# A change to a kernel

A Trainium2 kernel in raw Bass for eight cores. Each change is traced through the code before it is run; then its result is given, and at the end why.

## The inputs

From the reference program:

~~~python
D_MODEL = 1024
BATCH = 8
SEQ = 2048
DEPTH = 2
HEAD_DIM = 64
SWA_Q_HEADS = 8
SWA_KV_HEADS = 2
SWA_WINDOW = 128
MOBA_HEADS = 8
MOBA_BLOCK = 256
MOBA_TOPK = 3
MOBA_Q_CHUNK = 32
D_FF = 4 * D_MODEL
ROPE_THETA = 10000.0
NORM_EPS = 1e-6
NEG_INF = -1e30
SWA_Q_W = SWA_Q_HEADS * HEAD_DIM
SWA_KV_W = SWA_KV_HEADS * HEAD_DIM
MOBA_W = MOBA_HEADS * HEAD_DIM
IN_SPLITS = [SWA_Q_W, SWA_KV_W, SWA_KV_W, MOBA_W, MOBA_W, MOBA_W, D_MODEL, D_MODEL]
IN_W = int(sum(IN_SPLITS))
IN_OFFSETS = [int(o) for o in np.cumsum(IN_SPLITS)[:-1]]
_gather_bh = jax.vmap(jax.vmap(_take_blocks))
def setup_inputs(seed: int = 0) -> dict:
    key = jax.random.key(seed)
    ks = jax.random.split(key, 20)
    f32 = jnp.float32
    def nrm(k, shape, scale):
        return jax.random.normal(k, shape, f32) * scale
    x = jax.random.normal(ks[0], (BATCH, SEQ, D_MODEL), f32)
    c = jax.random.normal(ks[1], (BATCH, D_MODEL), f32)
    offs = jax.random.randint(ks[2], (BATCH, 1), 0, 1024, dtype=jnp.int32)
    positions = (jnp.arange(SEQ, dtype=jnp.int32)[None, :] + offs).astype(jnp.int32)
    return {
        "x": x,
        "c": c,
        "positions": positions,
        "rms_mix": 1.0 + nrm(ks[3], (DEPTH, D_MODEL), 0.05),
        "rms_mlp": 1.0 + nrm(ks[4], (DEPTH, D_MODEL), 0.05),
        "w_ada": nrm(ks[5], (DEPTH, D_MODEL, 6 * D_MODEL), 0.5 * D_MODEL ** -0.5),
        "b_ada": nrm(ks[6], (DEPTH, 6 * D_MODEL), 0.02),
        "w_in": nrm(ks[7], (DEPTH, D_MODEL, IN_W), D_MODEL ** -0.5),
        "q_norm_swa": 1.0 + nrm(ks[8], (DEPTH, HEAD_DIM), 0.05),
        "k_norm_swa": 1.0 + nrm(ks[9], (DEPTH, HEAD_DIM), 0.05),
        "q_norm_moba": 1.0 + nrm(ks[10], (DEPTH, HEAD_DIM), 0.05),
        "k_norm_moba": 1.0 + nrm(ks[11], (DEPTH, HEAD_DIM), 0.05),
        "swa_sinks": nrm(ks[12], (DEPTH, SWA_Q_HEADS), 0.5),
        "w_o_swa": nrm(ks[13], (DEPTH, SWA_Q_W, D_MODEL), SWA_Q_W ** -0.5),
        "w_o_moba": nrm(ks[14], (DEPTH, MOBA_W, D_MODEL), MOBA_W ** -0.5),
        "w_out": nrm(ks[15], (DEPTH, D_MODEL, D_MODEL), D_MODEL ** -0.5),
        "w_up": nrm(ks[16], (DEPTH, D_MODEL, D_FF), D_MODEL ** -0.5),
        "w_down": nrm(ks[17], (DEPTH, D_FF, D_MODEL), D_FF ** -0.5),
    }
~~~

## The kernel

This version passes the check below. Parts that the changes do not touch are left out, as marked.

~~~python
import numpy as np
from contextlib import ExitStack
import concourse.bass as bass
import concourse.mybir as mybir
from concourse.bass_utils import run_bass_kernel_spmd
F32 = mybir.dt.float32
BF16 = mybir.dt.bfloat16
I32 = mybir.dt.int32
AF = mybir.ActivationFunctionType
ALU = mybir.AluOpType
AX = mybir.AxisListType
D = 1024
SEQ = 2048
NT = 16
NS = 4
DFF = 4096
INW = 4352
EPS = 1e-6
# ... lines 19 to 23 left out
class Sched:
    def __init__(self):
        self.ops = []
# ... lines 27 to 30 left out
    def add(self, alts, reads=(), writes=(), dma_key=None, nbytes=0, tab=None):
# ... lines 32 to 59 left out
        self.ops.append(dict(alts=alts, eng=alts[0][0], fn=alts[0][1], dur=alts[0][2], deps=deps,
                             dma_key=dma_key, nbytes=nbytes, signal=False, vt=self.vt, tab=tab, tiles=tiles))
        return idx
    def window(self, first, t0, t1, last=None):
        ops = self.ops[first:last]
        total = sum(o['dur'] for o in ops) or 1.0
        acc = 0.0
        for o in ops:
            o['vt'] = t0 + (t1 - t0) * acc / total
            acc += o['dur']
    def schedule(self):
        ops = self.ops
# ... lines 72 to 106 left out
        SEM = 0.08
# ... lines 108 to 131 left out
        order = []
        for _ in range(n):
# ... lines 134 to 186 left out
            for j in succ[i]:
                left[j] -= 1
                pe_pe = e == 'pe' and ops[j]['eng'] == 'pe' and len(ops[j]['alts']) == 1
                rt = free[e] if pe_pe else done + SEM
# ... lines 191 to 203 left out
        self.ops = new
        self.last_writer = {k: pos[w] for k, w in self.last_writer.items()}
    def emit(self, nc, stack, final_wait_keys=()):
        ops = self.ops
# ... lines 208 to 230 left out
        sems = {e: stack.enter_context(nc.semaphore('s_' + e)) for e in ENGS if cnt[e] > 0}
        dsems = {k: stack.enter_context(nc.semaphore('d_%s' % k)) for k in dcnt}
# ... lines 233 to 236 left out
        for i, op in enumerate(ops):
# ... lines 238 to 250 left out
            for k, (v, d) in sorted(need.items(), key=lambda x: -x[1][1]):
                if kn.get(k, 0) >= v:
                    continue
                waits.append((k, v))
# ... lines 255 to 262 left out
        def run(engname, eng):
            for i in per_eng[engname]:
                op = ops[i]
                for (kind, name), v in op['waits']:
                    eng.wait_ge(dsems[name] if kind == 'd' else sems[name], v)
# ... lines 268 to 289 left out
class Tile:
# ... lines 291 to 294 left out
        self.more = more
        self.line = line
# ... lines 297 to 305 left out
    def view(self, shape, dt=F32, bank=0):
        return View(self, bank * 2048, tuple(shape), dt)
class Arena:
# ... lines 309 to 315 left out
    def view(self, off, shape, dt):
        return View(self, off, tuple(shape), dt)
class View:
    def __init__(self, arena, off, shape, dt, p0=0, p1=128, idx=None, bc=None):
        self.arena, self.off, self.shape, self.dt = arena, off, shape, dt
# ... lines 321 to 323 left out
    def __getitem__(self, key):
        if not isinstance(key, tuple):
            key = (key,)
# ... lines 327 to 352 left out
    def ap(self):
        esz = DSIZE[self.dt]
        n = int(np.prod(self.shape))
        e0 = (self.arena.base + self.off) // esz
        base = self.arena.t[self.dt][self.p0:self.p1, e0:e0 + n]
        if len(self.shape) > 1:
            names = ' '.join('d%d' % i for i in range(len(self.shape)))
            kw = {'d%d' % i: self.shape[i] for i in range(1, len(self.shape))}
            base = base.rearrange('p (%s) -> p %s' % (names, names), **kw)
        return base[(slice(None),) + tuple(self.idx)]
    @property
    def keys(self):
# ... lines 365 to 386 left out
        if self.p1 > 64:
            halves.append(1)
        return [(self.arena.name, gi, h) for gi in grains for h in halves]
class Raw:
    def __init__(self, ap, keys=()):
        self.ap = ap
        self.keys = list(keys)
TABS = {AF.Ln: 'ln', AF.Tanh: 'tanh', AF.Silu: 'silu', AF.Sin: 'sin'}
def _bc(v, where, n):
    a = v.ap
    dims = [list(x) for x in a.ap]
# ... lines 398 to 404 stand in the diff
            cb[m + 32, 128 + m] = -1.0
        else:
# ... lines 407 to 422 stand in the diff
KV = 131072
TR = 172032
SB_BYTES = 212736
def build_program(L=2):
    nc = bass.Bass("TRN2", target_bir_lowering=False)
    x_d = nc.dram_tensor("x", [SEQ, D], F32, kind="ExternalInput").ap()
    out_d = nc.dram_tensor("out", [SEQ, D], F32, kind="ExternalOutput").ap()
    pos_d = nc.dram_tensor("pos", [SEQ], I32, kind="ExternalInput").ap()
# ... lines 431 to 438 stand in the diff
    w_ob_d = nc.dram_tensor("w_o_moba", [L, 512, D], F32, kind="ExternalInput").ap()
# ... lines 440 to 463 stand in the diff
            return sb(XS0 + s * 16384 + 8192, (8, 512), BF16)
# ... lines 465 to 477 stand in the diff
        cin = sb(VB + 2064, (8,), F32)
        esink = sb(VB + 2112, (16,), F32)
        kmean = sb(VB + 2304, (4, 8), F32)
        kmpad = sb(VB + 2432, (4, 64), BF16)
# ... lines 482 to 508 stand in the diff
        rot = {}
        def nxt(name, lst):
            i = rot.get(name, 0)
            rot[name] = i + 1
            return lst[i % len(lst)]
        def fsize(v):
            a = v.ap
            n = 1
            for x in a.ap[1:] if hasattr(a, 'ap') else a.shape[1:]:
                n *= x[1] if hasattr(x, '__len__') else x
            return n
        def mms(items, after=()):
            r, w = list(after), []
            dur = 0.0
            parts = []
            for n_, (out, lhsT, rhs, start, stop) in enumerate(items):
                r += list(lhsT.keys) + list(rhs.keys)
                if not start:
                    r += list(out.keys)
                w += list(out.keys)
                nfree = fsize(rhs)
                dur += max(nfree / 2400.0, 0.05) + 0.004 if n_ == 0 else 0.03
                parts.append((out, lhsT, rhs, start, stop))
            def fn(e, parts=parts):
                ins = None
                for o, l_, rr, a, b in parts:
                    ins = e.matmul(o.ap, l_.ap, rr.ap, start=a, stop=b)
                return ins
            S.add([('pe', fn, dur)], r, w)
# ... lines 538 to 545 stand in the diff
            if eng == 'dve':
                return 0.155 + n / 960.0 / fast
            return 0.25 + n * (0.0022 if two else 0.00155)
        def act(out, in_, func, bias=None, scale=1.0):
            r = list(in_.keys)
            kw = {'scale': scale}
            d = cost('act', fsize(in_))
            if bias is not None:
                r += list(bias.keys)
                kw['bias'] = bias.ap
                d += 0.09
            S.add([('act', lambda e, o=out, i=in_: e.activation(out=o.ap, in_=i.ap, func=func, **kw), d)],
                  r, out.keys, tab=TABS.get(func))
        def tt(out, in0, in1, op, engs=('dve',), fast=1):
            def fn(e, o=out, a=in0, b=in1):
                return e.tensor_tensor(out=o.ap, in0=a.ap, in1=b.ap, op=op)
            n = fsize(out)
            S.add([(g, fn, cost(g, n, True, fast)) for g in engs], list(in0.keys) + list(in1.keys), out.keys)
        def ts(out, in0, s1, s2, op0, op1=None, engs=('dve',), fast=1):
            r = list(in0.keys)
            a1, a2 = s1, s2
            if isinstance(s1, (View, Raw)):
                r += list(s1.keys)
                a1 = s1.ap
            if isinstance(s2, (View, Raw)):
                r += list(s2.keys)
                a2 = s2.ap
            def fn(e, o=out, a=in0):
                if op1 is None:
                    return e.tensor_scalar(out=o.ap, in0=a.ap, scalar1=a1, scalar2=None, op0=op0)
                return e.tensor_scalar(out=o.ap, in0=a.ap, scalar1=a1, scalar2=a2, op0=op0, op1=op1)
            S.add([(g, fn, cost(g, fsize(out), False, fast)) for g in engs], r, out.keys)
        def stt(out, in0, sc, in1, op0, op1):
            r = list(in0.keys) + list(in1.keys)
            a = sc
            if isinstance(sc, (View, Raw)):
                r += list(sc.keys)
                a = sc.ap
            S.add([('dve', lambda e, o=out, x=in0, y=in1: e.scalar_tensor_tensor(
                out=o.ap, in0=x.ap, scalar=a, in1=y.ap, op0=op0, op1=op1), cost('dve', fsize(out)) + 0.05)], r, out.keys)
        def cp(out, in_, engs=('dve',), fast=1):
            alts = []
            n = fsize(out)
            for g in engs:
                if g == 'act':
                    alts.append((g, lambda e, o=out, i=in_: e.copy(out=o.ap, in_=i.ap), cost(g, n)))
                else:
                    alts.append((g, lambda e, o=out, i=in_: e.tensor_copy(out=o.ap, in_=i.ap), cost(g, n, False, fast)))
            S.add(alts, in_.keys, out.keys)
# ... lines 595 to 600 left out
        def dma(out, in_, eng='sp', key=None, after=()):
            n = 128 * 4 * fsize(out if isinstance(out, View) else in_)
            if key is None:
                dmac[eng] += 1
                key = '%s%d' % (eng, dmac[eng] % 28)
            S.add([(eng, lambda e, o=out.ap, i=in_.ap: e.dma_start(out=o, in_=i), 0.45 if eng == 'sp' else 1.0)],
                  list(in_.keys) + list(after), out.keys, dma_key=key, nbytes=n)
        def wdma(dst, src2d):
            dma(dst, Raw(src2d.rearrange("(kc p) c -> p kc c", p=128)), 'pool')
        ALL = [(b,) for b in range(8)]
        pool_banks = [ALL]
# ... lines 612 to 623 stand in the diff
            cp(esk[g * 64:(g + 1) * 64], SBV.view(esink.off, (L, 2, 4), F32)[g * 64:(g + 1) * 64, :, g])
        memset(kmpad, 0.0)
        def modv(l):
            return vec(l, 272, 48)
        def A1(l):
            return vec(l, 464, 8)
        def A2(l):
            return vec(l, 496, 8)
        def GAIN(l, i):
            return vec(l, 64 + i, 1) if False else sb(VB + l * 1024 + (64 + i) * 4, (1,), F32)
        def ada_group(l, g, wA):
            c0 = g * 2
            dma(wA, Raw(w_ada_d[l, :, c0 * 128:(c0 + 2) * 128].rearrange("(kc p) c -> p kc c", p=128)), 'pool')
            pm = ps((2,), more=True, line='ada')
            for j in range(2):
                for k in range(8):
                    mm(pm[:, j:j + 1], wA[:, k, j * 128:(j + 1) * 128], silc[:, k:k + 1], k == 0, k == 7)
            tt(modv(l)[:, c0:c0 + 2], pm, vec(l, 16, 48) if False else sb(VB + l * 1024 + (16 + c0) * 4, (2,), F32),
               ALU.add)
        def ada_fin(l, part):
            mv = modv(l)
            if part == 0:
# ... lines 646 to 652 stand in the diff
                     qa=sb(RW + 16384, (8, 512), BF16), qb=sb(RW + 24576, (8, 512), BF16), kva=wkva)
            wdma(w['kva'], w_in_d[l, :, 512:768])
            wdma(w['kb'], w_in_d[l, :, 1280:1792])
            wdma(w['vb'], w_in_d[l, :, 1792:2304])
            return w
        def load_wq(l, w, t):
            at(t)
            nat = sb(KV + 32768, (8, 512), BF16)
            wdma(nat, w_in_d[l, :, 0:512])
            n5 = sb(KV + 32768, (8, 2, 4, 64), BF16)
            q5 = sb(RW + 16384, (8, 4, 2, 64), BF16)
# ... lines 664 to 691 stand in the diff
            TWO_PI = float(2 * np.pi)
            cp(x, posi[:, s])
            ts(x, x, invf, None, ALU.mult)
            ts(C, x, 1.0 / TWO_PI, None, ALU.mult)
            cp(Ci, C)
            cp(C, Ci)
            stt(A_, C, -C1, x, ALU.mult, ALU.add)
            stt(A_, C, -C2, A_, ALU.mult, ALU.add)
            ts(C, A_, float(np.pi), None, ALU.is_gt)
            stt(A_, C, -TWO_PI, A_, ALU.mult, ALU.add)
# ... lines 702 to 706 left out
            return cs
        def keep_table(s, cs, after=()):
            dma(Raw(cs_d[s], ['cs%d' % s]), cs.arena.view(cs.off, (1024,), F32), 'sp', after=after)
        at(-96.0)
        load_pos(0)
        for t in range(4):
            at(-90.0 + t)
            load_x(t)
        at(-95.0)
# ... lines 716 to 722 stand in the diff
        for k in range(8):
            for j in range(16):
                mm(pm0[:, j:j + 1], first[k][:, j * 128:(j + 1) * 128], silc[:, k:k + 1], k == 0 and j == 0, k == 7 and j == 15)
        tt(modv(0)[:, 0:16], pm0, sb(VB + 16 * 4, (16,), F32), ALU.add)
        ada_fin(0, 0)
# ... lines 728 to 730 left out
        tabs += [rope_table(s) for s in range(2, 4)]
        gates = [first[5].keys, W1['kb'].keys, W1['vb'].keys]
        for t in range(4, NT):
            at(-60.0 + t)
            load_x(t, gates[t // 4 - 1])
        load_wq(0, W1, 4.0)
# ... lines 737 to 795 stand in the diff
            pin = ps((512,), more=True, line='qk')
            for k in range(8):
                mm(pin, wcols(k), h[:, k], k == 0, k == 7)
            act(sq_, pin, AF.Square)
            pm = ps((512,))
            mm(pm, Bones, sq_, True, True)
            act(r_, pm, AF.Ln, bias=epsc)
            act(r_, r_, AF.Exp, scale=-0.5)
            stt(xn_, pin, gain, r_, ALU.mult, ALU.mult)
            pr = ps((512,))
            mm(pr, Rt, xn_, True, True)
# ... lines 807 to 819 stand in the diff
            tsl = slice(tq * 128, (tq + 1) * 128)
            pva = ps((128,), more=True, line='v')
            for k in range(8):
                mm(pva, h[:, k, tsl], w['kva'][:, k, 128:256], k == 0, k == 7)
            cp(vst[:, c, 0:128], pva, engs=('act', 'dve'))
            pvb = ps((512,), more=True, line='v')
            for k in range(8):
# ... lines 827 to 834 stand in the diff
                v_block(s, p, w)
                qk_item(lambda k, p=p: w['kb'][:, k, p * 128:(p + 1) * 128], s, GAIN(l, 3), kbT[:, p, sl], cs)
            for b in range(2 * s, 2 * s + 2):
                if b > 6:
                    continue
                reduce(kmean[:, :, b:b + 1], kbT[:, :, b * 256:(b + 1) * 256])
                for p in range(4):
                    for hf in range(2):
                        h = 2 * p + hf
# ... lines 844 to 850 stand in the diff
            for p in range(4):
                qk_item(lambda k, p=p: w['qb'][:, k, p * 128:(p + 1) * 128], s, GAIN(l, 2), A[:, 4 + p], cs)
        def gate_bias(s):
            A = ATs(s)
            bt = biasT[s % 2]
            for tq in range(4):
                qsl = slice(tq * 128, (tq + 1) * 128)
                nb = (s * 4 + tq) // 2
                pgt = tile(SC1, line='sc')
                pg = pgt.view((64,))
# ... lines 861 to 873 left out
                pt = ps((128,), BF16, SC1, line='sc')
# ... lines 875 to 879 left out
        def att_stage(l, s):
# ... lines 881 to 888 left out
            for tq in range(4):
# ... lines 890 to 893 left out
                pn, pd = tn.view((512,)), td.view((512,))
                for ci, c in enumerate(chunks):
                    ts_ = tile(SC2, line='sc')
                    sc = ts_.view((2, 4, 128))
# ... lines 898 to 905 left out
                dn = nxt('den', den)
# ... lines 907 to 911 left out
            for p in range(4):
                nch = 4 * s + 4
                pn, pd = ps((512,), F32, [(4,)], line='num'), ps((512,), F32, [(5,)], line='den')
                for j in range(nch):
                    cl = j - 4 * s
                    q0 = max(cl, 0) * 128
                    sc = ps((2, 512), F32, SC2, line='sc')
# ... lines 919 to 936 left out
                dn = nxt('den', den)
# ... lines 938 to 956 left out
        def c_mix(s, w, mx):
            A, h = ATs(s), hTs(s)
            for j in range(8):
                q, jc = j // 4, (j % 4) * 128
                for gi, (wo, a0) in enumerate((('oa', 0), ('ob', 4))):
                    p1 = ps((512,), more=True, line='c')
                    for k in range(8):
                        mm(p1, w['g'][gi * 2 + q][:, k, jc:jc + 128], h[:, k], k == 0, k == 7)
                    act(ctmp[gi], p1, AF.Tanh, scale=0.5)
                    p3 = ps((512,), line='c')
                    for k in range(4):
# ... lines 968 to 985 stand in the diff
            up = [sb(bo + q * 8192, (8, 512), BF16) for q in range(2)]
            dn = [sb(bo + 16384 + q * 8192, (8, 512), BF16) for q in range(2)]
            for q in range(2):
                wdma(up[q], w_up_d[l, :, g * 1024 + q * 512:g * 1024 + (q + 1) * 512])
            for q in range(2):
                wdma(dn[q], w_dn_d[l, g * 1024:(g + 1) * 1024, q * 512:(q + 1) * 512])
            return up, dn
        def h2(s):
            return sb(KV + s * 8192, (8, 512), BF16)
        def mlp_up(s, up, u):
            for f in range(8):
# ... lines 997 to 1046 stand in the diff
            for s in range(NS):
# ... lines 1048 to 1053 stand in the diff
            c_t = [(165, 240), (240, 320), (320, 400), (400, 428)]
            def c_window(fn, t0, t1, *args):
                i0 = len(S.ops)
                fn(*args)
                S.window(i0, T + t0, T + t1)
            for s in range(NS):
                i0 = len(S.ops)
                att_stage(l, s)
                S.window(i0, T + at_t[s][0], T + at_t[s][1])
                if s > 0:
# ... lines 1064 to 1079 stand in the diff
                if g < 3:
                    MN = load_mlp(l, g + 1, T - 40.0)
                elif l + 1 < L:
                    W1 = load_w1(l + 1, T - 40.0)
                    load_wq(l + 1, W1, T - 40.0)
                for s in range(NS):
                    i0 = len(S.ops)
                    u = ubuf[un % 2]
                    un += 1
# ... lines 1089 to 1112 stand in the diff
                    MW = MN
        S.schedule()
        S.emit(nc, st, final_wait_keys=outkeys)
    nc._plan = S
# ... lines 1117 to 1122 left out
def _in_maps(x, c, positions, rms_mix, rms_mlp, b_ada, q_norm_swa, k_norm_swa, q_norm_moba, k_norm_moba,
             swa_sinks, weights):
    cb, cf = _host_consts()
    L = 2
    vecs = np.zeros((128, L * 68), np.float32)
    pidx = np.arange(128) % 64
    for l in range(L):
        o = l * 68
        vecs[:, o + 0:o + 8] = rms_mix[l].reshape(8, 128).T
        vecs[:, o + 8:o + 16] = rms_mlp[l].reshape(8, 128).T
        vecs[:, o + 16:o + 64] = b_ada[l].reshape(48, 128).T
        vecs[:, o + 64] = q_norm_swa[l][pidx]
        vecs[:, o + 65] = k_norm_swa[l][pidx]
        vecs[:, o + 66] = q_norm_moba[l][pidx]
        vecs[:, o + 67] = k_norm_moba[l][pidx]
    maps = []
# ... lines 1139 to 1145 stand in the diff
def kernel(x, c, positions, rms_mix, rms_mlp, w_ada, b_ada, w_in, q_norm_swa, k_norm_swa,
           q_norm_moba, k_norm_moba, swa_sinks, w_o_swa, w_o_moba, w_out, w_up, w_down):
    f = lambda a: np.ascontiguousarray(np.asarray(a, dtype=np.float32))
    x = f(x)
    weights = dict(w_ada=f(w_ada), w_in=f(w_in), w_o_swa=f(w_o_swa), w_o_moba=f(w_o_moba),
                   w_out=f(w_out), w_up=f(w_up), w_down=f(w_down))
    args = (f(c), np.asarray(positions), f(rms_mix), f(rms_mlp), f(b_ada), f(q_norm_swa), f(k_norm_swa),
            f(q_norm_moba), f(k_norm_moba), f(swa_sinks), weights)
    n = x.shape[0]
# ... lines 1155 to 1157 left out
~~~

## The check

Each version is built for the chip and then run in the instruction-level simulator with its race detector on. The run must end, and the outputs must be finite and agree with the reference within bounds. A version can fail by a data race, a semaphore race, a deadlock, NaN or inf, wrong values, a read of memory that it has not written, or a refusal by the build. The simulator fills memory that was never written with NaN and refuses most reads of bytes that still belong to an earlier tile.

## Change 1, to the kernel above

~~~diff
--- before.py
+++ after.py
@@ -398,7 +398,7 @@
     dims.insert(where, [0, n])
     return Raw(bass.AP(a.tensor, a.offset, dims), v.keys)
 def _host_consts():
-    cb = np.zeros((128, 768), np.float32)
+    cb = np.zeros((128, 640), np.float32)
     cb[:, 0:128] = np.eye(128, dtype=np.float32)
     for m in range(128):
         if m % 64 < 32:
@@ -407,16 +407,14 @@
             cb[m - 32, 128 + m] = 1.0
     cb[0:64, 256:320] = 1.0 / 64
     cb[64:128, 320:384] = 1.0 / 64
-    cb[:, 384:512] = 1.0 / 1024
     kk = np.arange(128)[:, None]
     qq = np.arange(128)[None, :]
-    cb[:, 512:640] = np.where(kk <= qq, 1.0, 0.0)
-    cb[:, 640:768] = np.where(kk > qq, 1.0, 0.0)
-    cf = np.zeros((128, 136), np.float32)
-    cf[:, 0:128] = np.eye(128, dtype=np.float32)
+    cb[:, 384:512] = np.where(kk <= qq, 1.0, 0.0)
+    cb[:, 512:640] = np.where(kk > qq, 1.0, 0.0)
+    cf = np.zeros((128, 8), np.float32)
     p = np.arange(128)
-    cf[:, 128] = (10000.0 ** (-((p % 32).astype(np.float32)) / 32.0)).astype(np.float32)
-    cf[:, 129] = EPS
+    cf[:, 0] = (10000.0 ** (-((p % 32).astype(np.float32)) / 32.0)).astype(np.float32)
+    cf[:, 1] = EPS
     return cb, cf
 XS0 = 0
 RW = 65536
@@ -431,8 +429,9 @@
     cT_d = nc.dram_tensor("cT", [128, 8], F32, kind="ExternalInput").ap()
     vec_d = nc.dram_tensor("vecs", [128, L * 68], F32, kind="ExternalInput").ap()
     sink_d = nc.dram_tensor("sinks", [L, 8], F32, kind="ExternalInput").ap()
-    cb_d = nc.dram_tensor("cb", [128, 768], F32, kind="ExternalInput").ap()
-    cf_d = nc.dram_tensor("cf", [128, 136], F32, kind="ExternalInput").ap()
+    cb_d = nc.dram_tensor("cb", [128, 640], F32, kind="ExternalInput").ap()
+    cf_d = nc.dram_tensor("cf", [128, 8], F32, kind="ExternalInput").ap()
+    b_ada_d = nc.dram_tensor("b_ada", [L, 6 * D], F32, kind="ExternalInput").ap()
     w_ada_d = nc.dram_tensor("w_ada", [L, D, 6 * D], F32, kind="ExternalInput").ap()
     w_in_d = nc.dram_tensor("w_in", [L, D, INW], F32, kind="ExternalInput").ap()
     w_oa_d = nc.dram_tensor("w_o_swa", [L, 512, D], F32, kind="ExternalInput").ap()
@@ -440,24 +439,24 @@
     w_out_d = nc.dram_tensor("w_out", [L, D, D], F32, kind="ExternalInput").ap()
     w_up_d = nc.dram_tensor("w_up", [L, D, DFF], F32, kind="ExternalInput").ap()
     w_dn_d = nc.dram_tensor("w_down", [L, DFF, D], F32, kind="ExternalInput").ap()
-    xsp_d = [[nc.dram_tensor("xsp%d_%d" % (l, s), [128, 8, 512], F32, kind="Internal").ap() for s in range(NS)]
-             for l in range(L)]
+    xsp_d = [nc.dram_tensor("xsp%d" % s, [128, 4, D], F32, kind="Internal").ap() for s in range(NS)]
     cs_d = [nc.dram_tensor("cs%d" % s, [128, 1024], F32, kind="Internal").ap() for s in range(NS)]
     S = Sched()
     with ExitStack() as st:
+        T0 = TR + 5376
         sbt = st.enter_context(nc.sbuf_tensor("SB", [128, SB_BYTES // 2], BF16))
         SBA = Arena('SB', sbt, 256)
         SBV = Arena('SBV', sbt, 8)
         PSA = Arena('PS', st.enter_context(nc.psum_tensor("PS", [128, 4096], F32)), 2048)
         def sb(off, shape, dt):
-            return (SBV if TR <= off < TR + 6144 else SBA).view(off, shape, dt)
+            return (SBV if TR <= off < T0 else SBA).view(off, shape, dt)
         lines = {}
         def tile(allow=None, more=False, line=None):
             return Tile(PSA, allow or pool_banks[0], more, lines.setdefault(line, [1]) if line else None)
         def ps(shape, dt=F32, allow=None, more=False, line=None):
             return tile(allow, more, line).view(shape, dt)
         def xslot(s):
-            return sb(XS0 + s * 16384, (8, 512), F32)
+            return sb(XS0 + s * 16384, (4, 1024), F32)
         def ATs(s):
             return sb(XS0 + s * 16384, (8, 512), BF16)
         def hTs(s):
@@ -465,13 +464,11 @@
         identb = sb(TR, (128,), BF16)
         Rt = sb(TR + 256, (128,), BF16)
         Bones = sb(TR + 512, (128,), BF16)
-        Oones = sb(TR + 768, (128,), BF16)
-        mL = sb(TR + 1024, (128,), BF16)
-        mU = sb(TR + 1280, (128,), BF16)
-        identf = sb(TR + 1536, (128,), F32)
-        invf = sb(TR + 2048, (1,), F32)
-        epsc = sb(TR + 2052, (1,), F32)
-        VB = TR + 2304
+        mL = sb(TR + 768, (128,), BF16)
+        mU = sb(TR + 1024, (128,), BF16)
+        invf = sb(TR + 1280, (1,), F32)
+        epsc = sb(TR + 1284, (1,), F32)
+        VB = TR + 1312
         def vec(l, off, n):
             return sb(VB + l * 1024 + off, (n,), F32)
         silc = sb(VB + 2048, (8,), BF16)
@@ -482,27 +479,29 @@
         gsb = sb(VB + 2944, (8, 8), F32)
         biasq = sb(VB + 3200, (2, 8, 8), BF16)
         rkf = sb(VB + 3456, (56,), F32)
-        T0 = TR + 6144
+        ones64 = sb(VB + 3680, (64,), BF16)
+        sums = [sb(VB + 3808 + i * 32, (4,), F32) for i in range(3)]
+        roots = [sb(VB + 3808 + i * 32 + 16, (4,), F32) for i in range(3)]
         Pb = [sb(T0 + i * 2048, (2, 512), BF16) for i in range(4)]
-        nm_r, nm_t = sb(T0 + 30464, (512,), F32), sb(T0 + 32512, (512,), F32)
-        nrm_rs = [sb(T0 + o, (512,), F32) for o in (0, 8192, 10240)]
-        nrm_t = [sb(T0 + 2048 + i * 2048, (512,), F32) for i in range(2)]
-        sqs = [sb(T0 + 6144 + i * 2048, (512,), F32) for i in range(3)]
+        xnb = [sb(T0 + 8192 + i * 2048, (1024,), BF16) for i in range(4)]
         den = [sb(T0 + 8192 + i * 2048, (512,), F32) for i in range(2)]
         biasT = [sb(T0 + 12288 + i * 1024, (512,), BF16) for i in range(2)]
-        ones64 = sb(T0 + 14336, (64,), BF16)
         esk = sb(VB + 2176, (L, 4), F32)
-        cmpo = T0 + 16384
-        mixs = [sb(T0 + 18176, (8, 512), BF16), sb(T0, (8, 512), BF16)]
-        ctmp = [sb(T0 + 26368 + i * 2048, (512,), F32) for i in range(2)]
-        wkva = sb(T0 + 30464, (8, 256), BF16)
-        ubuf = [sb(T0 + 12288 + i * 8192, (8, 512), BF16) for i in range(2)]
+        cmpo = T0 + 14336
+        mixs = [sb(T0 + 18432, (8, 512), BF16), sb(T0, (8, 512), BF16)]
+        ctmp = [sb(T0 + 26624 + i * 2048, (512,), F32) for i in range(2)]
+        gt1 = sb(T0 + 30720, (1024,), F32)
+        gt2 = sb(T0 + 26624, (1024,), F32)
+        wkva = sb(T0 + 30720, (8, 256), BF16)
+        ubuf = mixs
+        ytmp = [[sb(T0 + 16384, (512,), F32)], [sb(T0 + o, (512,), F32) for o in (16384, 30720, 32768)],
+                [sb(T0 + 8192 + i * 2048, (512,), F32) for i in range(4)]]
         qkset = []
         for i in range(4):
             o = RW + 32768 + i * 6144
             qkset.append((sb(o, (512,), BF16), sb(o + 1024, (512,), BF16), sb(o + 2048, (512,), F32),
                           sb(o + 4096, (512,), F32)))
-        csb = [sb(RW + 57344 + i * 4096, (2, 512), F32) for i in range(2)]
+        csb = [sb((RW + 57344 if i < 2 else T0 + 18432) + i % 2 * 4096, (2, 512), F32) for i in range(4)]
         kaT = sb(KV + 16384, (SEQ,), BF16)
         kbT = sb(KV, (4, SEQ), BF16)
         vst = sb(KV + 20480, (16, 640), BF16)
@@ -538,8 +537,8 @@
         def mm(out, lhsT, rhs, start, stop):
             mms([(out, lhsT, rhs, start, stop)])
         def tr(out, in_, ident):
-            S.add([('pe', lambda e, o=out, i=in_, d=ident: e.transpose(o.ap, i.ap, d.ap),
-                    0.235 if in_.dt == F32 else 0.1)], list(in_.keys) + list(ident.keys), out.keys)
+            S.add([('pe', lambda e, o=out, i=in_, d=ident: e.transpose(o.ap, i.ap, d.ap), 0.064)],
+                  list(in_.keys) + list(ident.keys), out.keys)
         def cost(eng, n, two=False, fast=1):
             if eng == 'act':
                 return 0.175 + n * 0.000833
@@ -612,12 +611,12 @@
         def at(t):
             S.vt = t
         at(-100.0)
-        dma(sb(TR + 1536, (136,), F32), Raw(cf_d), 'sp')
+        dma(sb(TR + 1280, (8,), F32), Raw(cf_d), 'sp')
         dma(cin, Raw(cT_d), 'sp')
         for l in range(L):
             dma(vec(l, 0, 68), Raw(vec_d[:, l * 68:(l + 1) * 68]), 'sp')
         dma(esink, Raw(sink_d.rearrange("l h -> (l h)").partition_broadcast(128)), 'sp')
-        dma(sb(TR, (768,), BF16), Raw(cb_d), 'pool')
+        dma(sb(TR, (640,), BF16), Raw(cb_d), 'pool')
         act(silc, cin, AF.Silu)
         act(esink, esink, AF.Exp)
         for g in range(2):
@@ -646,7 +645,20 @@
                 stt(A1(l), mv[:, 8:16], 1.0, sb(VB + l * 1024, (8,), F32), ALU.add, ALU.mult)
             else:
                 stt(A2(l), mv[:, 32:40], 1.0, sb(VB + l * 1024 + 32, (8,), F32), ALU.add, ALU.mult)
-                ts(mv[:, 16:24], mv[:, 16:24], 0.5, None, ALU.mult)
+        def ada_gate(l, c0, gt, bufs, half):
+            dma(gt, Raw(b_ada_d[l, c0:c0 + 1024].partition_broadcast(128)), 'sp')
+            for q in range(4):
+                wA = bufs[q % len(bufs)]
+                cols = slice(c0 + q * 256, c0 + (q + 1) * 256)
+                dma(wA, Raw(w_ada_d[l, :, cols].rearrange("(kc p) c -> p kc c", p=128)), 'pool')
+                pm = ps((256,), more=True, line='ada')
+                for k in range(8):
+                    sc = silc[:, k:k + 1]
+                    mm(pm, Raw(sc.ap.to_broadcast([128, 128]), sc.keys), wA[:, k], k == 0, k == 7)
+                g = gt[:, q * 256:(q + 1) * 256]
+                tt(g, pm, g, ALU.add)
+                if half:
+                    ts(g, g, 0.5, None, ALU.mult, engs=('dve', 'pool'), fast=2)
         def load_w1(l, t):
             at(t)
             w = dict(kb=sb(RW, (8, 512), BF16), vb=sb(RW + 8192, (8, 512), BF16),
@@ -664,28 +676,20 @@
             for g in range(2):
                 cp(q5[:, :, :, g], n5[:, :, g], engs=('dve', 'pool'), fast=4)
             wdma(w['qb'], w_in_d[l, :, 768:1280])
-        adab = [sb(T0 + 18176 + i * 4096, (8, 256), BF16) for i in range(3)]
-        xin = [sb((XS0 + 3 * 16384 if i < 4 else RW) + i * 4096, (8, 128), F32) for i in range(8)]
+        adab = [sb(T0 + i * 4096, (8, 256), BF16) for i in range(2)]
         def load_x(t, after=()):
-            xi = xin[t % 8]
-            dma(xi, Raw(x_d[t * 128:(t + 1) * 128, :].rearrange("p (a b) -> p a b", b=128)), 'sp', after=after)
             s, tq = t // 4, t % 4
-            xs = xslot(s)
-            for hb in range(2):
-                pv = ps((4, 128))
-                for kk in range(4):
-                    tr(pv[:, kk], xi[:, hb * 4 + kk], identf)
-                cp(xs[:, hb * 4:hb * 4 + 4, tq * 128:(tq + 1) * 128], pv, engs=('act', 'dve'))
-        posi = sb(XS0 + 2 * 16384, (4, 512), I32)
+            dma(xslot(s)[:, tq], Raw(x_d[t * 128:(t + 1) * 128, :]), 'sp', after=after)
+        posi = sb(RW + 16384, (4, 512), I32)
         def load_pos(h):
             n = slice(h * 1024, (h + 1) * 1024)
             dma(posi[:, 2 * h:2 * h + 2], Raw(pos_d[n].partition_broadcast(128).rearrange("p (a b) -> p a b", b=512)),
                 'sp')
         def rope_table(s):
-            P0 = KV + 32768 if s % 2 == 0 else XS0 + 2 * 16384 + 8192
+            P0 = KV + 32768 if s % 2 == 0 else RW + 24576
             x = sb(P0, (512,), F32)
             C, Ci = sb(P0 + 2048, (512,), F32), sb(P0 + 4096, (512,), I32)
-            cs = csb[s] if s < 2 else sb(T0 + 18176 + (s - 2) * 4096, (2, 512), F32)
+            cs = csb[s]
             B_, A_ = cs[:, 0], cs[:, 1]
             C1 = 6.28125
             C2 = float(2 * np.pi - 6.28125)
@@ -716,7 +720,7 @@
         tabs = [rope_table(s) for s in range(2)]
         at(-80.0)
         first = [sb(RW + 32768 + i * 4096, (2048,), BF16) for i in range(6)] + [
-            sb(T0 + 12288, (2048,), BF16), sb(T0 + 18176, (2048,), BF16)]
+            sb(T0 + i * 4096, (2048,), BF16) for i in range(2)]
         for k in range(8):
             dma(first[k], Raw(w_ada_d[0, k * 128:(k + 1) * 128, 0:2048]), 'pool')
         pm0 = ps((16,))
@@ -737,59 +741,37 @@
         at(30.0)
         for s in range(NS):
             keep_table(s, tabs[s], xslot(3).keys)
-        def spill(l, s):
-            dma(Raw(xsp_d[l][s], ['xsp%d_%d_%d' % (l, s, j) for j in range(8)]), xslot(s), 'sp')
-        def norm(s, acol, bcol, dest, order):
+        def spill(s):
+            dma(Raw(xsp_d[s], ['xsp%d_%d' % (s, h) for h in range(2)]), xslot(s), 'sp')
+        def norm(s, acol, bcol, dest):
             xs = xslot(s)
-            nrm_r = nm_r
-            pm = ps((512,), more=True, line='norm')
-            for n_, k in enumerate(order):
-                def f_act(e, o=dest[:, k].ap, i=xs[:, k].ap):
-                    return e.activation(out=o, in_=i, func=AF.Square)
-                def f_tt(e, o=dest[:, k].ap, i=xs[:, k].ap):
-                    return e.tensor_tensor(out=o, in0=i, in1=i, op=ALU.mult)
-                S.add([('act', f_act, cost('act', 512)), ('pool', f_tt, cost('pool', 512, True))],
-                      xs[:, k].keys, dest[:, k].keys)
-            for n_, k in enumerate(order):
-                mms([(pm, Oones, dest[:, k], n_ == 0, n_ == 7)], dest.keys if n_ == 0 else ())
-            act(nrm_r, pm, AF.Ln, bias=epsc)
-            act(nrm_r, nrm_r, AF.Exp, scale=-0.5)
-            for k in order:
-                t_ = nm_t
-                stt(t_, xs[:, k], acol[:, k:k + 1], nrm_r, ALU.mult, ALU.mult)
-                o, b = dest[:, k], bcol[:, k:k + 1]
-                def f_id(e, o=o.ap, i=t_.ap, b=b.ap):
-                    return e.activation(out=o, in_=i, func=AF.Identity, bias=b)
-                def f_ts(e, o=o.ap, i=t_.ap, b=b.ap):
-                    return e.tensor_scalar(out=o, in0=i, scalar1=b, scalar2=None, op0=ALU.add)
-                S.add([('act', f_id, cost('act', 512) + 0.09), ('pool', f_ts, cost('pool', 512))],
-                      list(t_.keys) + list(b.keys), o.keys)
-        def norm_in_place(s, acol, bcol):
-            xs, dest = xslot(s), hTs(s)
-            nrm_r = nxt('nr', nrm_rs)
-            pm = ps((512,))
-            for k in range(8):
-                q = nxt('sqt', sqtmp2)
-                def f_act(e, o=q.ap, i=xs[:, k].ap):
-                    return e.activation(out=o, in_=i, func=AF.Square)
-                def f_tt(e, o=q.ap, i=xs[:, k].ap):
-                    return e.tensor_tensor(out=o, in0=i, in1=i, op=ALU.mult)
-                S.add([('act', f_act, cost('act', 512)), ('pool', f_tt, cost('pool', 512, True))],
-                      xs[:, k].keys, q.keys)
-                mm(pm, Oones, q, k == 0, k == 7)
-            act(nrm_r, pm, AF.Ln, bias=epsc)
-            act(nrm_r, nrm_r, AF.Exp, scale=-0.5)
-            for k in range(7, -1, -1):
-                t_ = nxt('nt', nrm_t)
-                stt(t_, xs[:, k], acol[:, k:k + 1], nrm_r, ALU.mult, ALU.mult)
-                o, b = dest[:, k], bcol[:, k:k + 1]
-                def f_id(e, o=o.ap, i=t_.ap, b=b.ap):
-                    return e.activation(out=o, in_=i, func=AF.Identity, bias=b)
-                def f_ts(e, o=o.ap, i=t_.ap, b=b.ap):
-                    return e.tensor_scalar(out=o, in0=i, scalar1=b, scalar2=None, op0=ALU.add)
-                S.add([('act', f_id, cost('act', 512) + 0.09), ('pool', f_ts, cost('pool', 512))],
-                      list(t_.keys) + list(b.keys), o.keys)
-        sqtmp2 = [sb(T0 + o, (512,), BF16) for o in (6144, 7168, 12288, 13312)]
+            sm, rt = nxt('sum', sums), nxt('root', roots)
+            for tq in range(4):
+                j, q = xnb[tq], sm[:, tq:tq + 1]
+                S.add([('act', lambda e, o=j.ap, i=xs[:, tq].ap, a=q.ap: e.activation(
+                    out=o, in_=i, func=AF.Square, accum_out=a), cost('act', 1024) + 0.1)],
+                    xs[:, tq].keys, list(j.keys) + list(q.keys))
+            act(rt, sm, AF.Ln, bias=epsc, scale=1.0 / 1024)
+            act(rt, rt, AF.Exp, scale=-0.5)
+            for tq in range(4):
+                o, i, r = xnb[tq], xs[:, tq], rt[:, tq:tq + 1]
+                def f_id(e, o=o.ap, i=i.ap, r=r.ap):
+                    return e.activation(out=o, in_=i, func=AF.Identity, scale=r)
+                def f_ts(e, o=o.ap, i=i.ap, r=r.ap):
+                    return e.tensor_scalar(out=o, in0=i, scalar1=r, scalar2=None, op0=ALU.mult)
+                S.add([('act', f_id, cost('act', 1024)), ('pool', f_ts, cost('pool', 1024)),
+                       ('dve', f_ts, cost('dve', 1024, False, 2))], list(i.keys) + list(r.keys), o.keys)
+            for kb in range(8):
+                pt = ps((512,), BF16)
+                for tq in range(4):
+                    tr(pt[:, tq * 128:(tq + 1) * 128], xnb[tq][:, kb * 128:(kb + 1) * 128], identb)
+                o, a, b = dest[:, kb], acol[:, kb:kb + 1], bcol[:, kb:kb + 1]
+                def f_id(e, o=o, i=pt, a=a, b=b):
+                    return e.activation(out=o.ap, in_=i.ap, func=AF.Identity, scale=a.ap, bias=b.ap)
+                def f_ts(e, o=o, i=pt, a=a, b=b):
+                    return e.tensor_scalar(out=o.ap, in0=i.ap, scalar1=a.ap, scalar2=b.ap, op0=ALU.mult, op1=ALU.add)
+                S.add([('act', f_id, cost('act', 512) + 0.09), ('dve', f_ts, cost('dve', 512))],
+                      list(pt.keys) + list(a.keys) + list(b.keys), o.keys)
         def qk_item(wcols, s, gain, dest, cs):
             h = hTs(s)
             sq_, xn_, r_, t_ = nxt('qk', qkset)
@@ -807,13 +789,9 @@
             tt(t_, xn_, cs[:, 0], ALU.mult, engs=('dve', 'pool'))
             tt(r_, pr, cs[:, 1], ALU.mult)
             tt(dest, t_, r_, ALU.add, engs=('dve', 'pool'))
-        kept = tabs + tabs[:2]
         def load_cs(s):
-            c = csb[s % 2]
-            if kept:
-                return kept.pop(0)
+            c = csb[s]
             dma(c.arena.view(c.off, (1024,), F32), Raw(cs_d[s], ['cs%d' % s]), 'sp')
-            return c
         def v_block(s, tq, w):
             h = hTs(s)
             c = s * 4 + tq
@@ -827,8 +805,10 @@
                 mm(pvb, h[:, k, tsl], w['vb'][:, k], k == 0, k == 7)
             cp(vst[:, c, 128:640], pvb, engs=('act', 'dve'))
         def kv_stage(l, s, w):
-            cs = load_cs(s)
-            norm_in_place(s, A1(l), modv(l)[:, 0:8])
+            cs = csb[s]
+            if l > 0:
+                load_cs(s)
+            norm(s, A1(l), modv(l)[:, 0:8], hTs(s))
             sl = slice(s * 512, (s + 1) * 512)
             qk_item(lambda k: w['kva'][:, k, 0:128], s, GAIN(l, 1), kaT[:, sl], cs)
             for p in range(4):
@@ -844,7 +824,7 @@
                         ts(kmpad[hf * 64:(hf + 1) * 64, p, h * 8 + b:h * 8 + b + 1],
                            kmean[hf * 64:(hf + 1) * 64, p, b:b + 1], 1.0 / 256, None, ALU.mult)
         def q_stage(l, s, w):
-            cs = load_cs(s)
+            cs = csb[s]
             A = ATs(s)
             for p in range(4):
                 qk_item(lambda k, p=p: w['qa'][:, k, p * 128:(p + 1) * 128], s, GAIN(l, 0), A[:, p], cs)
@@ -968,18 +948,26 @@
                         mm(p3, w[wo][:, k, j * 128:(j + 1) * 128], A[:, a0 + k], k == 0, k == 3)
                     stt(ctmp[gi], ctmp[gi], 1.0, p3, ALU.add, ALU.mult)
                 tt(mx[:, j], ctmp[0], ctmp[1], ALU.add, engs=('dve', 'pool'))
-        def c_out(l, s, w, mx):
+        def gated_sum(s, tq, hf, pd, gt, tmps):
+            js = slice(hf * 512, (hf + 1) * 512)
+            y, x = nxt('y%d' % len(tmps), tmps), xslot(s)[:, tq, js]
+            tt(y, pd, gt[:, js], ALU.mult)
+            tt(x, x, y, ALU.add, engs=('dve', 'pool'))
+        def c_out(l, s, w, mx, tmps):
             xs = xslot(s)
-            for h_ in range(2):
-                js = slice(h_ * 4, h_ * 4 + 4)
-                dma(xs[:, js], Raw(xsp_d[l][s][:, js], ['xsp%d_%d_%d' % (l, s, j) for j in range(h_ * 4, h_ * 4 + 4)]),
-                    'sp')
-            for j in range(8):
-                q, jc = j // 4, (j % 4) * 128
-                p5 = ps((512,), line='c')
-                for k in range(8):
-                    mm(p5, w['out'][q][:, k, jc:jc + 128], mx[:, k], k == 0, k == 7)
-                stt(xs[:, j], p5, modv(l)[:, 16 + j:17 + j], xs[:, j], ALU.mult, ALU.add)
+            for h in range(2):
+                tqs = slice(h * 2, h * 2 + 2)
+                if l == 0:
+                    src = Raw(x_d[s * 512 + h * 256:s * 512 + (h + 1) * 256].rearrange("(t p) c -> p t c", p=128))
+                else:
+                    src = Raw(xsp_d[s][:, tqs], ['xsp%d_%d' % (s, h)])
+                dma(xs[:, tqs], src, 'sp')
+            for tq in range(4):
+                for hf in range(2):
+                    p5 = ps((512,), line='c')
+                    for k in range(8):
+                        mm(p5, mx[:, k, tq * 128:(tq + 1) * 128], w['out'][hf][:, k], k == 0, k == 7)
+                    gated_sum(s, tq, hf, p5, gt1, tmps)
         def load_mlp(l, g, t):
             at(t)
             bo = RW + (g % 2) * 32768
@@ -997,50 +985,34 @@
                 pu = ps((512,), line='mlp')
                 for k in range(8):
                     mm(pu, up[f // 4][:, k, (f % 4) * 128:(f % 4 + 1) * 128], h2(s)[:, k], k == 0, k == 7)
-                sq = nxt('sq', sqs)
-                act(sq, pu, AF.Square)
-                stt(u[:, f], pu, 0.0, sq, ALU.is_gt, ALU.mult)
-        def mlp_down(l, s, dn, u):
-            xs = xslot(s)
-            for j in range(8):
-                pd = ps((512,), line='mlp')
-                for f in range(8):
-                    mm(pd, dn[j // 4][:, f, (j % 4) * 128:(j % 4 + 1) * 128], u[:, f], f == 0, f == 7)
-                stt(xs[:, j], pd, modv(l)[:, 40 + j:41 + j], xs[:, j], ALU.mult, ALU.add)
-        ostage = [sb(RW + i * 16384, (4, 8, 128), F32) for i in range(2)]
+                act(u[:, f], pu, AF.Square)
+                stt(u[:, f], pu, 0.0, u[:, f], ALU.is_gt, ALU.mult)
+        outkeys = []
+        def mlp_down(l, s, dn, u, tmps, last):
+            for tq in range(4):
+                t = s * 4 + tq
+                for hf in range(2):
+                    pd = ps((512,), line='mlp')
+                    for f in range(8):
+                        mm(pd, u[:, f, tq * 128:(tq + 1) * 128], dn[hf][:, f], f == 0, f == 7)
+                    gated_sum(s, tq, hf, pd, gt2, tmps)
+                    if last:
+                        js = slice(hf * 512, (hf + 1) * 512)
+                        key = 'out%d_%d' % (t, hf)
+                        outkeys.append(key)
+                        dma(Raw(out_d[t * 128:(t + 1) * 128, js], [key]), xslot(s)[:, tq, js], 'sp',
+                            key='xo%d' % (t % 4))
         adam = [sb(KV + 32768 + i * 4096, (8, 256), BF16) for i in range(2)]
-        outkeys = []
-        def store_out(s):
-            xo = ostage[s % 2]
-            xs = xslot(s)
-            step = 8 if s < 3 else 2
-            for j in range(8):
-                pv = ps((4, 128))
-                for tq in range(4):
-                    tr(pv[:, tq], xs[:, j, tq * 128:(tq + 1) * 128], identf)
-                cp(xo[:, :, j], pv, engs=('act', 'dve'))
-                if (j + 1) % step == 0:
-                    j0 = j + 1 - step
-                    key = 'out%d_%d' % (s, j0)
-                    for tq in range(4):
-                        t = s * 4 + tq
-                        outkeys.append('%s_%d' % (key, tq))
-                        dma(Raw(out_d[t * 128:(t + 1) * 128, j0 * 128:(j + 1) * 128].rearrange(
-                            "p (a b) -> p a b", b=128), ['%s_%d' % (key, tq)]), xo[:, tq, j0:j + 1], 'sp',
-                            key='xo%d' % (tq % 4))
         T = 0.0
         for l in range(L):
-            if l == 0:
-                for s in range(NS):
-                    spill(0, s)
             for s in range(NS):
                 i0 = len(S.ops)
                 kv_stage(l, s, W1)
                 S.window(i0, T + s * 17.0, T + s * 17.0 + 20.0)
                 if l == 0:
                     i0 = len(S.ops)
-                    for g in range(8 + 4 * s, 12 + 4 * s):
-                        ada_group(0, g, adab[g % 3 if s == 3 else 2])
+                    for g in range(12 + 2 * s, 14 + 2 * s):
+                        ada_group(0, g, adab[g % 2])
                     if s == 3:
                         ada_fin(0, 1)
                     S.window(i0, T + s * 17.0, T + s * 17.0 + 17.0)
@@ -1048,6 +1020,10 @@
                 i0 = len(S.ops)
                 q_stage(l, s, W1)
                 S.window(i0, T + 68.0 + 18.0 * s, T + 86.0 + 18.0 * s)
+                if s == 2:
+                    i0 = len(S.ops)
+                    ada_gate(l, 2048, gt1, [sb(T0 + 8192 + i * 4096, (8, 256), BF16) for i in range(2)], True)
+                    S.window(i0, T + 100.0, T + 136.0)
             pool_banks[0] = [(6,), (7,)]
             WC = load_c(l, T + 60.0)
             at_t = [(138, 160), (160, 240), (240, 320), (320, 400)]
@@ -1064,16 +1040,17 @@
                     t0, t1 = c_t[s - 1]
                     c_window(c_mix, t0, t0 * 0.3 + t1 * 0.7, s - 1, WC, mixs[0])
                     if s < 3:
-                        c_window(c_out, t0 * 0.3 + t1 * 0.7, t1, l, s - 1, WC, mixs[0])
+                        c_window(c_out, t0 * 0.3 + t1 * 0.7, t1, l, s - 1, WC, mixs[0], ytmp[0])
             pool_banks[0] = ALL
             c_window(c_mix, 400, 428, 3, WC, mixs[1])
-            c_window(c_out, 428, 442, l, 2, WC, mixs[0])
-            c_window(c_out, 442, 456, l, 3, WC, mixs[1])
+            c_window(c_out, 428, 442, l, 2, WC, mixs[0], ytmp[0])
+            c_window(c_out, 442, 456, l, 3, WC, mixs[1], ytmp[0])
+            c_window(ada_gate, 430, 456, l, 5120, gt2, adam, False)
             T += 456.0
             MW = load_mlp(l, 0, T - 60.0)
             for s in range(NS):
                 i0 = len(S.ops)
-                norm(s, A2(l), modv(l)[:, 24:32], h2(s), range(8))
+                norm(s, A2(l), modv(l)[:, 24:32], h2(s))
                 S.window(i0, T - 56.0 + 28.0 * s, T - 36.0 + 28.0 * s)
             un = 0
             for g in range(4):
@@ -1089,24 +1066,23 @@
                     mlp_up(s, MW[0], u)
                     S.window(i0, T, T + 14.0)
                     i0 = len(S.ops)
-                    mlp_down(l, s, MW[1], u)
+                    mlp_down(l, s, MW[1], u, ytmp[min(g, 1) + 1], g == 3 and l == L - 1)
                     S.window(i0, T + 14.0, T + 28.0)
                     if l + 1 < L:
                         i0 = len(S.ops)
                         m = g * 4 + s
-                        for n_ in range(24 * m // 12, min(24, 24 * (m + 1) // 12)):
-                            ada_group(l + 1, n_, adam[n_ % 2])
-                            if n_ == 7:
-                                ada_fin(l + 1, 0)
-                            if n_ == 23:
-                                ada_fin(l + 1, 1)
+                        cols = list(range(8)) + list(range(12, 20))
+                        n_ = cols[m]
+                        ada_group(l + 1, n_, adam[m % 2])
+                        if n_ == 7:
+                            ada_fin(l + 1, 0)
+                        if n_ == 19:
+                            ada_fin(l + 1, 1)
                         S.window(i0, T, T + 28.0)
                     if g == 3:
                         i0 = len(S.ops)
                         if l + 1 < L:
-                            spill(l + 1, s)
-                        else:
-                            store_out(s)
+                            spill(s)
                         S.window(i0, T + 28.0, T + 45.0)
                     T += 28.0
                 if g < 3:
@@ -1139,7 +1115,7 @@
     for b in range(x.shape[0]):
         m = dict(x=np.ascontiguousarray(x[b]), pos=np.ascontiguousarray(positions[b]).astype(np.int32),
                  cT=np.ascontiguousarray(c[b].reshape(8, 128).T), vecs=vecs,
-                 sinks=np.ascontiguousarray(swa_sinks), cb=cb, cf=cf)
+                 sinks=np.ascontiguousarray(swa_sinks), b_ada=np.ascontiguousarray(b_ada), cb=cb, cf=cf)
         m.update(weights)
         maps.append(m)
     return maps
~~~

### Trace

1. Hunks in order.
- Constants: `cb` is 640 columns, `cf` 8; `Oones` and `identf` go; `b_ada_d` is added; `xsp_d` is one tensor per s.
- Layout: `T0 = TR + 5376`, `VB = TR + 1312`; `xslot` is token-major (4, 1024); among the new or moved are `ones64`, `sums`, `roots`, `xnb`, `gt1`, `gt2`, `ytmp`, `ubuf = mixs`, four `csb`.
- `tr`: cost only. Constant DMAs follow the new offsets.
- `ada_fin` loses the 0.5; `ada_gate` is new (broadcast DMA, broadcast `lhsT`).
- `adab`, `posi`, `P0`, `first[6..7]` move; `load_x` is a plain DMA.
- One `norm` with `accum_out` and bf16 PE transposes replaces two.
- `load_cs`, `kv_stage`, `q_stage` use `csb[s]`.
- `gated_sum`, `c_out`, `mlp_down` are token-major; `store_out` goes.
- Main loop: ada group lists, `ada_gate` calls, `spill(s)`. Host map gains `b_ada`.

2. Constants. Host columns 384:512 and 512:640 in bf16 are bytes 768 and 1024, matching `mL` and `mU`. The 640 columns end at byte 1280, where `cf` starts; its 32 bytes end at 1312 = `VB`. `roots[2]` ends at VB+3808+64+32 = VB+3904 = TR+5216, below `T0`. `rkf` ends at VB+3456+224 = VB+3680, the start of `ones64`. The fill of `ones64` and the uses of `cmpo` are left out.

3. Space. T0 = 172032+5376 = 177408, which is 693×256, so the 256-byte grains stay aligned. The highest views end at T0+30720+4096 = T0+34816 = 212224, under `SB_BYTES` 212736.

4. Rope setup. `posi` is RW+16384..24576 and the odd `P0` is RW+24576..30720, the homes of `qa` and `qb`. `load_wq(0, W1, 4.0)` is traced after `tabs += [rope_table(s) for s in range(2, 4)]`, so those writes follow the reads. `first[6..7]` at T0..T0+8192 are read by `pm0` before `adab` reuses the bytes. `csb[2]`, `csb[3]` are T0+18432..26624.

5. Do the tables survive until `q_stage(l, 3)`? Between come `xnb` (T0+8192..16384), `adab` (T0..8192), the gate buffers (T0+8192..16384) and `gt1` (T0+30720); none overlaps. `mixs[0]` overwrites them in `c_mix`, later. In layer 1 `if l > 0: load_cs(s)` refills all four from `cs_d` under key `cs%d`, written by `keep_table`. The weights `W1` at RW..RW+32768 stay below RW+57344, and `load_cs` is traced after the last read of the g=3 MLP weights.

6. `norm`. In `kv_stage`, `dest` is `hTs(s)`, the upper half of `xslot(s)`. All eight reads `xs[:, tq]` are traced before the first write `dest[:, kb]`. The mean is `scale=1.0 / 1024` inside `Ln`. `pt` is 512 bf16, 1024 bytes, one bank; each transpose writes 128 elements from byte tq×256. The Trainium skill's page "PSUM — Partial Sum Buffer" states that a 2-byte transpose overwrites without accumulating and lands correctly in even, word-aligned runs, which these are. The evacuation uses `act` or `dve`, with one PSUM input; `acol[:, kb]` is per feature, as the transposed rows are. Each `sm[:, tq]` is a separate 4-byte `accum_out`, listed in the write keys; with 8-byte grains pairs share a key, which only adds order. Whether the accumulator starts at zero for each instruction: the Trainium skill does not say.

7. Modulation columns. Layer 0: `pm0` gives 0:16; groups 12+2s, 13+2s for s=0..3 are 12..19, columns 24..39. `A2` needs 32:40, `bcol` 24:32; both are written before `ada_fin(0, 1)`. Layer 1: m = 0..15 maps to 0..7 and 12..19, with `ada_fin` at m=7 and m=15. Columns 16:24 and 40:48 are no longer read. Offsets 2048 = 16×128 and 5120 = 40×128 select the same gates, and `half=True` restores the 0.5 for the tanh form.

8. `ada_gate`. `lhsT` is `silc[:, k]` broadcast to [128, 128] with step 0, so every output partition gets the sum over k; `pm` is 256 fp32, inside a bank. Dim 0 remains the partitions. The step of 0 lies within the column step range of -1,023 to 1,024 that "TensorE: Matmul & The Clock Gate" gives for fast weight load. The builder's own check is not printed. The casting weight DMA is on `pool`; the bias DMA is fp32 to fp32 with a repeated source.

9. Does `gt1` clobber `wkva`, both at T0+30720? `kva` is read only in `kv_stage`; all four are traced before `ada_gate` at `s == 2` of the q loop. `gt1` is read through `c_out(l, 3)`. `ytmp[1]` (g=0) then reuses 30720 and 32768. `load_w1(l + 1)` at g=3 loads `wkva`, while g=1..3 use `ytmp[2]` at T0+8192..16384, so the new weights stay intact.

10. `gt2` is T0+26624..30720, over `ctmp`; its `ada_gate` is traced after the last `c_mix`. `mixs[0]` ends at 26624 exactly. `adam` is KV+32768..40960, the tail of `vst` (KV+20480..40960), dead after `att_stage(l, 3)`; `h2` ends at KV+32768.

11. `xnb` against `den` and `biasT` (8192..14336): `norm` runs outside the attention stage. `ytmp[0]` is 16384..18432; `cmpo` starts at 14336 and its extent is left out. The old gap from `cmpo` to `mixs[0]` was 18176−16384 = 1792 bytes, the new gap is 2048, so it fits.

12. `c_out`. Row s×512+h×256+t×128+p matches `load_x` tile s×4+tq. The reload overwrites `ATs(s)` and `hTs(s)`; `c_mix(s)` is traced first for every s (s=2: `c_mix` in the loop, `c_out` after). `p5` is mx[:, k, tokens]ᵀ times `w['out'][hf][:, k]`, 128 tokens by 512 columns, equal in shape to `gt[:, js]`. Layer 1 reads `xsp_d[s]` under `xsp%d_%d`, the keys `spill(s)` writes at g=3 of layer 0.

13. `mlp_up`. `act(u[:, f], pu, AF.Square)` then `stt` reads `pu` and `u[:, f]`: the dependency through `u` separates ACT and DVE on the bank. The value is rounded to bf16 once, as before.

14. Output semaphores. `key='xo%d' % (t % 4)` now carries two DMAs in close succession, hf=0 and hf=1 of one t, with sources in `xslot`. "DMA: Bandwidth & Descriptors" warns that two DMAs in flight on one semaphore can meet each other's wait. No instruction writes `xslot` after these stores, so outside the `xo` keys themselves only the final wait on 32 `outkeys` depends on them; each semaphore totals 8×16 = 128. The handling of `dma_key` in `add` and `emit` is left out.

15. Weighing. No printed line shows a race, stale read or wrong index. Open points are the broadcast `lhsT`, the accumulator start and the shared `xo` keys, none decided by printed lines. The riskiest new access is `gt1` over `wkva`, closed by the trace order in step 9 and by `ytmp[min(g, 1) + 1]`. The forecast is a pass.

Verdict before the run: it passes the check (chance of passing: 66 in 100).

### Result

The version passed the check. It also gave the right result on a Trainium2 chip.

## Why change 1 passed

A near version failed with a data race:

~~~text
PsumBankConflict: PSUM bank conflict (core 0): DVE READ(PS) and the earlier Activation READ(PS) both use PSUM bank 1, partitions 0-31, and nothing orders them: the earlier instruction is Activation instruction #18 and engine DVE is only synchronized with Activation instructions through #12.
Prior Instruction I-13611 : ACT Activation out=[dt.bfloat16@SB_set+4608:[[106368, 128], [1, 512]]] in=[dt.bfloat16@PS_set+1536:[[8192, 128], [1, 512]], dt.float32@SB_set+43405:[[53184, 128], [1, 1]], dt.float32@SB_set+43453:[[53184, 128], [1, 1]], 0] func=ActivationFunctionType.Identity  update:S[s_act]++1
[cut]
~~~

From that version to this one:

~~~diff
--- before.py
+++ after.py
@@ -762,19 +762,15 @@
                 S.add([('act', f_id, cost('act', 1024)), ('pool', f_ts, cost('pool', 1024)),
                        ('dve', f_ts, cost('dve', 1024, False, 2))], list(i.keys) + list(r.keys), o.keys)
-            for k2 in range(4):
-                pt = ps((2, 512), BF16)
-                for k in range(2):
-                    kb = k2 * 2 + k
-                    for tq in range(4):
-                        tr(pt[:, k, tq * 128:(tq + 1) * 128], xnb[tq][:, kb * 128:(kb + 1) * 128], identb)
-                for k in range(2):
-                    kb = k2 * 2 + k
-                    o, i, a, b = dest[:, kb], pt[:, k], acol[:, kb:kb + 1], bcol[:, kb:kb + 1]
-                    def f_id(e, o=o, i=i, a=a, b=b):
-                        return e.activation(out=o.ap, in_=i.ap, func=AF.Identity, scale=a.ap, bias=b.ap)
-                    def f_ts(e, o=o, i=i, a=a, b=b):
-                        return e.tensor_scalar(out=o.ap, in0=i.ap, scalar1=a.ap, scalar2=b.ap, op0=ALU.mult, op1=ALU.add)
-                    S.add([('act', f_id, cost('act', 512) + 0.09), ('dve', f_ts, cost('dve', 512))],
-                          list(i.keys) + list(a.keys) + list(b.keys), o.keys)
+            for kb in range(8):
+                pt = ps((512,), BF16)
+                for tq in range(4):
+                    tr(pt[:, tq * 128:(tq + 1) * 128], xnb[tq][:, kb * 128:(kb + 1) * 128], identb)
+                o, a, b = dest[:, kb], acol[:, kb:kb + 1], bcol[:, kb:kb + 1]
+                def f_id(e, o=o, i=pt, a=a, b=b):
+                    return e.activation(out=o.ap, in_=i.ap, func=AF.Identity, scale=a.ap, bias=b.ap)
+                def f_ts(e, o=o, i=pt, a=a, b=b):
+                    return e.tensor_scalar(out=o.ap, in0=i.ap, scalar1=a.ap, scalar2=b.ap, op0=ALU.mult, op1=ALU.add)
+                S.add([('act', f_id, cost('act', 512) + 0.09), ('dve', f_ts, cost('dve', 512))],
+                      list(pt.keys) + list(a.keys) + list(b.keys), o.keys)
         def qk_item(wcols, s, gain, dest, cs):
             h = hTs(s)
~~~

The change could most easily have broken at the PSUM evacuation in the new `norm`, which is offered to two engines: `S.add([('act', f_id, ...), ('dve', f_ts, ...)], ...)`. The deciding rule comes from the Trainium skill's page "PSUM — Partial Sum Buffer": two engines on one bank and quadrant collide, reads against reads included, even on disjoint columns. The message applies the same rule.

The near version took `pt = ps((2, 512), BF16)`, 2048 bytes, one full bank, and issued two evacuations, of `pt[:, 0]` and `pt[:, 1]`. Both only read `pt` and write different `dest[:, kb]`, so no data dependency joined them. The prior instruction printed is an `Identity` activation reading 512 bf16 at `PS_set+1536`, which is byte 3072, the upper half of bank 1, so `pt[:, 1]`. The DVE read is likely the `f_ts` form on `pt[:, 0]`; its text is cut.

This version takes `pt = ps((512,), BF16)` inside `for kb in range(8)`. Each tile then has one reader, on whichever engine is chosen. Reuse of the bank starts with a transpose or a matmul; the lines that order it after the bank's earlier users are left out. The other two-engine read in the changed lines, `pu` in `mlp_up`, is ordered by `u[:, f]`, which ACT writes and the `stt` reads.

The trace in hindsight. Step 6 covered the deciding lines but did not ask how many instructions read one `pt`; the single reader per tile is what prevents the conflict. Step 13 made that check only for `pu`. In step 14, "each semaphore totals 8×16 = 128" stands. Step 11 compares unlike gaps: its new gap of 2048 bytes runs from `cmpo` to `ytmp[0]` at T0+16384, while the new gap from `cmpo` to `mixs[0]` is 18432−14336 = 4096 bytes; its conclusion is unaffected. The pass and the right chip result settle, for these inputs, the broadcast `lhsT` and the `accum_out` start; the simulator raised nothing on the shared `xo` keys. Step 11 inferred the extent of `cmpo` from the old gap of 1792 bytes, a guess. Steps 2, 4 and 14 rested on left-out lines: the `ones64` fill, the rope table's end, `dma_key` handling.

To carry over. When a change adds PSUM evacuations that may run on either ScalarE or VectorE, count the readers of each bank and quadrant: two reads of one bank and quadrant that can fall on two engines, even of different columns, need a dependency between them or a tile each.
